# A change to a kernel

A Trainium2 kernel in raw Bass for eight cores. Each change is traced through the code before it is run; then its result is given, and at the end why.

## The inputs

From the reference program:

~~~python
D_MODEL = 1024
BATCH = 1
SEQ = 1024
DEPTH = 2
GRID_W = 64
CTX_LEN = 256
CONV_WIDTH = 512
CONV_K = 3
N_HEADS = 8
N_KV_HEADS = 2
GROUP = N_HEADS // N_KV_HEADS
HEAD_DIM = 64
ATTN_WIDTH = N_HEADS * HEAD_DIM
KV_WIDTH = N_KV_HEADS * HEAD_DIM
WINDOW = 128
BLOCK = 128
ROPE_THETA = 10000.0
ROPE_FREQS = HEAD_DIM // 4
EPS = 1e-6
NEG = -1e30
IN_COLS = 4 * CONV_WIDTH + 2 * ATTN_WIDTH + 2 * KV_WIDTH + 2 * D_MODEL
kernel_name = "hybrid_conv_swa_dit_block"
_drawn_inputs = setup_inputs
def setup_inputs(seed: int = 0) -> dict:
    key = jax.random.key(seed)
    ks = jax.random.split(key, 14)
    nrm = jax.random.normal
    f32 = jnp.float32
    return {
        "x": nrm(ks[0], (BATCH, SEQ, D_MODEL), f32),
        "c": nrm(ks[1], (BATCH, D_MODEL), f32),
        "ctx": nrm(ks[2], (BATCH, CTX_LEN, D_MODEL), f32),
        "c_ctx": nrm(ks[3], (D_MODEL,), f32),
        "norm_w": 1.0 + 0.02 * nrm(ks[4], (DEPTH, D_MODEL), f32),
        "w_mod": nrm(ks[5], (DEPTH, D_MODEL, 3 * D_MODEL), f32) * (0.5 * D_MODEL ** -0.5),
        "b_mod": 0.01 * nrm(ks[6], (DEPTH, 3 * D_MODEL), f32),
        "w_in": nrm(ks[7], (DEPTH, D_MODEL, IN_COLS), f32) * D_MODEL ** -0.5,
        "conv_w": nrm(ks[8], (DEPTH, CONV_K, CONV_WIDTH), f32) * CONV_K ** -0.5,
        "w_a_out": nrm(ks[9], (DEPTH, CONV_WIDTH, D_MODEL), f32) * CONV_WIDTH ** -0.5,
        "w_b_out": nrm(ks[10], (DEPTH, ATTN_WIDTH, D_MODEL), f32) * ATTN_WIDTH ** -0.5,
        "attn_sink": 0.5 * nrm(ks[11], (DEPTH, N_HEADS), f32),
        "w_o": nrm(ks[12], (DEPTH, D_MODEL, D_MODEL), f32) * D_MODEL ** -0.5,
        "final_norm_w": 1.0 + 0.02 * nrm(ks[13], (D_MODEL,), f32),
    }
def setup_inputs(seed=0):
    import zlib
    import numpy as np
    out = dict(_drawn_inputs(seed))
    spreads = {}
    factors = {'ctx': 5.613, 'norm_w': 7.302, 'b_mod': 6.476, 'attn_sink': 8.0, 'final_norm_w': 2.742}
    for name, (base, spread) in spreads.items():
        noise = np.random.default_rng([zlib.crc32(name.encode()), seed]).standard_normal(out[name].shape)
        drawn = base * np.exp(spread * noise) if base else spread * noise
        out[name] = __import__('jax').numpy.asarray(drawn.astype(out[name].dtype))
    for name, factor in factors.items():
        out[name] = (out[name] * factor).astype(out[name].dtype)
    return out
~~~

## The kernel

This version passes the check below. Parts that the changes do not touch are left out, as marked.

~~~python
import concourse.bass as bass
import numpy as np
from concourse import mybir
from contextlib import ExitStack
F32 = mybir.dt.float32
F32R = mybir.dt.float32r
BF16 = mybir.dt.bfloat16
ACT = mybir.ActivationFunctionType
ALU = mybir.AluOpType
AX = mybir.AxisListType
CORES = 8
D, SEQ, CTX, DEPTH, GRID_W = 1024, 1024, 256, 2, 64
CONV, CONV_K, HEADS, KV_HEADS, HD = 512, 3, 8, 2, 64
ATT, BLK, EPS, NEG = HEADS * HD, 128, 1e-6, -1e30
SCALE = HD ** -0.5
P = 128
KT = D // P
CT = CONV // P
PAIRS = HEADS // 2
BANK = 512
# ... lines 21 to 27 left out
WIN = 5 * BLK
LAT = 3 * BLK
MAIN = LAT + 2
OUTER = WIN - MAIN
HALF = OUTER // 2
STORE = MAIN + CTX
MIX = LAT + CTX
KEYS = WIN + CTX
CTX_BLK = WIN // BLK
OWN = 2 * BLK - HALF
V_C = 0
V_NW = V_C + 2 * KT
V_BM = V_NW + DEPTH * KT
V_CW = V_BM + DEPTH * 3 * KT
V_FN = V_CW + DEPTH * CONV_K * CT
# ... lines 43 to 45 left out
V_ALL = V_SEL + 2
RAW = 4
WS = 3
MORE = 2 * WS
BANKS = 4
EARLY = 2
XCHUNKS = 4
XK = KT // XCHUNKS
GROUPS, ROWS = 4, 32
CHUNK = KEYS // GROUPS
MID = 5
# ... lines 57 to 63 stand in the diff
        self.kind, self.layer, self.i, self.split = kind, layer, i, split
        self.parts = []
        self.raw = self.u = self.begins = self.ends = self.mod = None
    def ws(self):
        return self.u if self.u <= WS else (self.u - 1) % WS
# ... lines 69 to 72 left out
class Pair:
    def __init__(self, n, layer, tiles):
        self.n, self.layer, self.tiles = n, layer, tiles
        self.rows_after = self.sum_after = 0
    def early(self):
# ... lines 78 to 80 left out
        self.n, self.layer, self.pair, self.block = n, layer, pair, block
        lat = block < CTX_BLK
        self.keys = ([block - 1, block, block + 1] if lat else []) + [CTX_BLK, CTX_BLK + 1]
# ... lines 84 to 89 left out
        self.part = Part(2 * BLK)
class Plan:
    def __init__(self):
        self.items, self.tiles, self.pairs, self.steps = [], [], [], []
# ... lines 94 to 96 left out
    def new_tile(self, kind, layer, i, split=False):
# ... lines 98 to 106 left out
        if kind in "vk":
# ... lines 108 to 110 left out
        elif kind in ("wa", "wb"):
# ... lines 112 to 115 left out
        elif kind in ("wo", "wc"):
            spans = [(LAT, "h", 1, 0)] if kind == "wo" else [(CTX, "h", MAIN, LAT)]
        elif kind in ("C", "U"):
# ... lines 119 to 128 left out
    def build(self):
        it = self.items
        due = []
        for layer in range(DEPTH):
# ... lines 133 to 144 left out
            def fill(n):
                while n > 0 and (begun or todo):
                    if not begun:
                        kind, i = todo.pop(0)
                        begun.extend(self.tile(kind, layer, i))
                    slot = begun.pop(0)
                    if slot[1].kind == "Z" and not begun:
                        convolve()
                    it.append(slot)
                    if slot[1].kind == "U" and not begun:
                        conv.append(slot[1])
                    n -= 1 if slot[1].kind != "wa" or layer else 0.5
# ... lines 157 to 159 left out
            def modulate(n=1):
                for _ in range(n):
                    if not rows and firsts:
                        at, i = firsts.pop(0)
# ... lines 164 to 174 left out
            def queries(pair):
                slots = self.tile("q", layer, pair)
                return slots, [("stack", slots[0][1], n) for n in range(len(slots))]
            if layer == 0:
                k, v = self.tile("k", 0, 0), self.tile("v", 0, 0)
                slots, stacks = queries(0)
                keys = k[0][1]
                early = [self.pair(0, j, KT + j) for j in range(KT)]
                def rows_at(j):
                    return [("row", early[j], 0), ("row", early[j], 1)] if j < KT else []
                def summed(j):
                    return [("modsum", early[j]), ("modk", j), ("norm0", j)] if j < KT else []
# ... lines 187 to 205 stand in the diff
                v, k = self.tile("v", 1, 0), self.tile("k", 1, 0)
                qs = [queries(pair) for pair in range(3)]
                it += [wc[0], ("stat", 1, 0), wc[1], wc[2], ("rstd", 1, 0)]
                while due:
                    it.append(("modsum", due.pop(0)))
# ... lines 211 to 220 left out
                keys = k[0][1]
# ... lines 222 to 226 left out
            for pair in range(PAIRS):
                for block in blocks:
                    st = self.step(layer, pair, block)
                    it.append(("scores", st))
                    stacks = []
                    if layer and pair + 1 < PAIRS:
                        stacks = qs[pair + 1][1]
                    if layer == 0 and block == blocks[-1] and pair + 1 < PAIRS:
                        fill(len(begun))
                        slots, stacks = queries(pair + 1)
# ... lines 237 to 253 left out
            for i in range(KT // 2):
                for kind, j in (("gb", 2 * i), ("gb", 2 * i + 1)):
                    it += self.tile(kind, layer, j)
# ... lines 257 to 265 left out
            for j in range(KT):
                it += self.tile("wo", layer, j)
                if layer == 0:
                    modulate()
            if layer == 0:
# ... lines 271 to 277 stand in the diff
        for n, item in enumerate(self.items):
            if item[0] == "row":
                t = item[1].tiles[item[2]]
                t.mod, self.mods = self.mods, self.mods + 1
                t.begins = t.ends = n
# ... lines 283 to 291 left out
            if item[0] in ("slot", "av"):
# ... lines 293 to 299 left out
                else:
                    part.s, part.bank, part.turn = slots, ring % BANKS, ring // BANKS
                    slots, ring = slots + 1, ring + 1
            if item[0] == "slot":
                t, part = item[1], item[1].parts[item[2]]
                if t.kind in "kq" and (part.src == "o" or part.col != MAIN):
                    part.rope, ropes = ropes, ropes + 1
                if t.kind in ("Z", "zb"):
                    part.tanh, tanhs = tanhs, tanhs + 1
                    if item[2] == 0:
                        self.th_tiles.append(t)
# ... lines 311 to 329 stand in the diff
            self.low_after.setdefault(low, []).append(t)
            self.split_after.setdefault(after, []).append(t)
            t.begins = after
        self.tiles.sort(key=lambda t: t.begins)
        for n, t in enumerate(self.tiles):
            t.raw = n
        self.tables_after = max(t.raw for pair in self.pairs if pair.early() for t in pair.tiles)
        early = {t.raw for pair in self.pairs if pair.early() for t in pair.tiles}
        last_split = [[t for t in self.split if t.ws() == w][-1] for w in range(WS)]
# ... lines 339 to 354 stand in the diff
            if RAW <= t.slot < RAW + MORE and not before:
                self.raw_before[t.raw] = last_split[(t.slot - RAW) // 2]
# ... lines 357 to 362 stand in the diff
    def find(self, kind, layer, i):
        return next(t for t in self.tiles if (t.kind, t.layer, t.i) == (kind, layer, i))
def norm_parts(layer):
    if layer == 0:
        return [("x", 0, MAIN, 0), ("x", MAIN, CTX, MAIN), ("o", 0, OUTER, STORE)]
# ... lines 368 to 374 left out
def build(nc, plan, xs_in, xo_in, vec_in, cos_in, sin_in, mask_in, wt, out):
    stack = ExitStack()
    with stack:
        def sb(name, shape, dt=F32):
            return stack.enter_context(nc.sbuf_tensor(name, shape, dt))
# ... lines 380 to 387 left out
        ident, ident_b, ones = sb("ident", [P, P]), sb("ident_b", [P, P], BF16), sb("ones", [P, P])
        mask = sb("mask", [P, 6, BLK], BF16)
        cos_s, sin_s = sb("cos_s", [P, WIN]), sb("sin_s", [P, WIN])
        eps = sb("eps", [P, 1])
        vec = sb("vec", [P, V_ALL])
# ... lines 393 to 399 stand in the diff
        z0 = zone([("more", [P, MORE, KT * P], F32)], [("ws", [P, WS, 2, KT * P], F32R)])
        more, ws = z0["more"], z0["ws"]
        hS = sb("hS", [P, 2, KT, STORE], F32R)
        z6 = zone([("mid", [P, MID, KT * P], F32)],
                  [("kS", [P, 2, KV_HEADS, KEYS], F32R), ("v_all", [P, KEYS // BLK, KV_HEADS, P], F32R)])
        mid, kS, v_all = z6["mid"], z6["kS"], z6["v_all"]
        z5 = zone([("early", [P, EARLY, KT * P], F32)], [("szb", [P, PAIRS, MIX], F32)])
        early, szb = z5["early"], z5["szb"]
# ... lines 408 to 425 left out
        yS, xs, yf, h_own, x_own = (z1[n] for n in ("yS", "xs", "yf", "h_own", "x_own"))
        xo, vraw, k_raw, k_shuf, k_out, m = (z2[n] for n in ("xo", "vraw", "k_raw", "k_shuf", "k_out", "m"))
# ... lines 428 to 431 left out
        pp = stack.enter_context(nc.psum_tensor("pp", [P, BANKS, BANK], F32))
        pS = stack.enter_context(nc.psum_tensor("pS", [P, 3 * BANK], F32))
        pM = stack.enter_context(nc.psum_tensor("pM", [P, BANK], F32))
        def sem(name):
# ... lines 436 to 444 stand in the diff
        mm_done = sem("mm_done")
        slot_read = sems("slot_read", BANKS + 2)
# ... lines 447 to 454 stand in the diff
            sem(n) for n in ("rope_cos", "rope_shuf", "rope_sin", "rope_out", "st_hi", "st_lo"))
        v_turned, v_hi, v_lo = sem("v_turned"), sem("v_hi"), sem("v_lo")
        scores_done, mx_ready, negm_ready, sinkin_ready, exp_done, den_ready, rden_ready, p_ready = (
            sem(n) for n in ("scores_done", "mx_ready", "negm_ready", "sinkin_ready", "exp_done",
                             "den_ready", "rden_ready", "p_ready"))
        turn_done, pt_hi, pt_lo, half_ready, att_done = (
            sem(n) for n in ("turn_done", "pt_hi", "pt_lo", "half_ready", "att_done"))
        tanh_done, pads_zero, conv_step, y_hi, y_lo = (
            sem(n) for n in ("tanh_done", "pads_zero", "conv_step", "y_hi", "y_lo"))
        m_done, m_hi, x1_got, x_kept, xw_ready, out_ready, out_sent = (
            sem(n) for n in ("m_done", "m_hi", "x1_got", "x_kept", "xw_ready", "out_ready", "out_sent"))
# ... lines 466 to 470 left out
        def wait_summed(eng, part):
            eng.wait_ge(mm_done, part.s + 1)
# ... lines 473 to 480 left out
        def conv_cols(part, n):
            if n:
                return slice(part.pos, part.pos + part.w)
            at = part.pos and MAIN
# ... lines 485 to 499 left out
        def m_before(layer, d, n):
            return 2 * d + n if layer == 0 else 2 * KT + d
# ... lines 502 to 508 stand in the diff
            return 3 * k + part if layer == 0 else 3 * KT + part * KT + k
        def h_of(part):
            return hO if part.src == "o" else hS
        def squares(k):
# ... lines 513 to 520 stand in the diff
        def stat_before(layer):
            return sum(STATS[n] for n in range(layer))
        def raw_tile(t):
            if t.slot < RAW:
                return raw[:, t.slot]
# ... lines 526 to 537 left out
        def wait_split(eng, t):
            eng.wait_ge(w_lo[t.ws()], t.ws_turn())
# ... lines 540 to 553 left out
        x_av = {layer: [st for st in plan.steps if st.layer == layer][-1].part for layer in range(DEPTH)}
# ... lines 555 to 559 left out
        def rope_cols(t, part):
            at = MAIN if part.src == "o" else part.col
            return slice(at, at + part.w)
        def rope_places(t, part):
            if t.kind == "k":
                at = part.pos - CTX if part.src == "o" else part.pos
                places = [(k_raw, part.pos), (k_shuf, at), (k_out, at)]
            else:
                places = [(tensor, part.pos) for tensor in (q_raw, q_shuf, q_out)]
            if part.rope is None:
                places = places[:1]
            return [tensor[:, at:at + part.w] for tensor, at in places]
# ... lines 572 to 584 left out
        def runs(blocks):
            out_ = []
            for n, b in enumerate(blocks):
                if out_ and out_[-1][1] + out_[-1][2] == b:
                    out_[-1][2] += 1
                else:
                    out_.append([n, b, 1])
            return out_
        @block.sync
        def _(sp):
            def load(t):
# ... lines 596 to 605 stand in the diff
                k = slice(n * XK, (n + 1) * XK)
                sp.dma_start(xs[:, k], xs_in[:, k]).then_inc(x_got[n], 16)
                sp.dma_start(xo[:, k], xo_in[:, k]).then_inc(x_got[n], 16)
            for t in plan.tiles:
                load(t)
                if t.raw == plan.tables_after:
                    sp.dma_start(cos_s[:], cos_in).then_inc(tab_got, 16)
                    sp.dma_start(sin_s[:], sin_in).then_inc(tab_got, 16)
                    sp.dma_start(mask_f[:], mask_in).then_inc(tab_got, 16)
            for h in range(2):
                sp.wait_ge(out_ready, h + 1)
                k = slice(h * KT // 2, (h + 1) * KT // 2)
                sp.dma_start(out[:, k], h_own[:, k, 0:BLK]).then_inc(out_sent, 16)
            sp.wait_ge(out_sent, 32)
        @block.gpsimd
        def _(pool):
            for t, value in ((silu_p, 0.0), (ident, 0.0), (ident_b, 0.0), (ones, 1.0), (eps, EPS)):
                pool.memset(t[:], value).then_inc(const_ready, 1)
            pool.wait_ge(const_ready, 3)
            for mat in (ident, ident_b):
                pool.affine_select(out=mat[:], in_=mat[:], compare_op=ALU.not_equal, fill=1.0,
                                   base=0, pattern=[[-1, P]], channel_multiplier=1)\
                    .then_inc(const_ready, 1)
        @block.scalar
        def _(act):
            def split_after(n):
                for t in plan.split_after.get(n, []):
                    if t.ws_before() is not None:
                        wait_used(act, plan.split[t.ws_before()])
                    wait_raw(act, t)
# ... lines 636 to 642 stand in the diff
                wait_roped(t, part)
                if t.layer:
                    act.wait_ge(scores_done, steps_before(1, 0))
                    for before in plan.mid_last[:4]:
                        wait_raw_free(act, before)
                else:
                    wait_used(act, plan.split[WS])
# ... lines 650 to 664 left out
            def take_raw(t, part):
                wait_summed(act, part)
                if t.kind == "q" and q_before(t):
                    act.wait_ge(st_lo, q_before(t).parts[-1].stack + 1)
# ... lines 669 to 672 left out
            act.wait_ge(vec_got, 16)
            act.activation(silu_t[:], vec[:, V_C:V_C + 2 * KT], ACT.Tanh, scale=0.5).then_inc(silu_tanh, 1)
            act.preload_act_table(ACT.Sqrt)
            for at, item in enumerate(plan.items):
# ... lines 677 to 682 stand in the diff
                    act.activation(to[:, 0:STORE], xs[:, k, :], ACT.Square).then_inc(sq_ready, 1)
                    act.activation(to[:, STORE:KEYS], xo[:, k, :], ACT.Square).then_inc(sq_ready, 1)
                elif kind == "stat":
                    layer, n = item[1:]
                    a, w = stat_parts(1)[n] if layer else (0, CHUNK)
                    act.wait_ge(const_ready, 7)
                    act.wait_ge(sum_done, stat_before(layer) + n + 1)
                    act.activation(acc[:, a:a + w] if layer else grouped(), pS[:, n * BANK:n * BANK + w], ACT.Sqrt,
                                   bias=eps[:, 0:1], scale=1.0 / D).then_inc(rms_ready, 1)
                elif kind == "spread":
                    for h in range(2):
                        act.wait_ge(spread_done, h + 1)
                        act.activation(acc[:, 2 * h * CHUNK:2 * (h + 1) * CHUNK].rearrange("p (g t) -> p g t", g=2),
                                       pp[:, 2 * h:2 * h + 2, 0:CHUNK], ACT.Copy, scale=1.0 / ROWS)\
                            .then_inc(acc_ready, 1)
                elif kind == "table":
                    act.preload_act_table(ACT.Exp)
                elif kind == "own":
                    for k in range(KT):
                        act.wait_ge(own_t, k + 1)
                        act.activation(h_own[:, k, :], h_own[:, k, :], ACT.Identity,
                                       bias=modv[:, 1, k, 0:1]).then_inc(own_ready, 1)
                elif kind == "row":
                    pair, e = item[1:]
                    if e:
# ... lines 708 to 716 stand in the diff
                        act.wait_ge(xn_ready, norm_before(0, part, k) + 1)
                        act.activation((hS if name == "x" else hO)[:, 0, k, col:col + w], hf[:, part, 0:w],
# ... lines 719 to 725 stand in the diff
                        act.activation(x_own[:], x1[:, :, OWN:OWN + BLK], ACT.Copy).then_inc(x_kept, 1)
                    _, col, w, _ = norm_parts(layer)[part]
                    s = 1 if col == MAIN else 0
                    for k in range(k0, k1):
# ... lines 730 to 733 left out
                        act.activation(hS[:, 0, k, col:col + w], h, ACT.Identity, bias=shift)\
                            .then_inc(hh_ready, 1)
# ... lines 736 to 814 left out
                elif kind == "scores":
# ... lines 816 to 820 left out
                    for h in range(2):
                        act.activation(prob[:, h, 0:st.W], pS[:, h * st.W:(h + 1) * st.W], ACT.Exp,
                                       bias=negm[:, b, h:h + 1], scale=SCALE,
# ... lines 824 to 852 left out
                elif kind == "final":
                    act.wait_ge(sum_done, stat_before(2) + 1)
                    act.activation(acc[:, 0:BLK], pS[:, 0:BLK], ACT.Sqrt, bias=eps[:, 0:1], scale=1.0 / D)\
                        .then_inc(rms_ready, 1)
                split_after(at)
        @block.vector
        def _(dve):
            def rope(t, part):
                before, shuf, after = rope_places(t, part)
                dve.wait_ge(tab_got, 48)
                wait_read(dve, part)
                dve.tensor_tensor(after, before, cos_s[:, rope_cols(t, part)], ALU.mult).then_inc(rope_cos, 1)
# ... lines 865 to 877 stand in the diff
                    for a, b, n in key_cols(t, part):
                        for g in range(KV_HEADS):
                            own = slice(g * HD, (g + 1) * HD)
# ... lines 881 to 893 left out
            def low(t):
# ... lines 895 to 907 left out
            def lowered(layer, part, k, h):
                name, col, w, _ = norm_parts(layer)[part]
                s = 1 if col == MAIN else 0
                to = hS if name == "x" else hO
# ... lines 912 to 916 left out
            def convolve(t):
# ... lines 918 to 932 left out
                elif layer or i:
                    split = ya_before(CT if layer else i)
                    dve.wait_ge(y_lo, split)
                    dve.wait_ge(y_hi, split)
                w = BLK if layer else STORE
                for tap in range(CONV_K):
                    at = V_CW + (layer * CONV_K + tap) * CT + i
# ... lines 940 to 942 left out
                    else:
                        dve.scalar_tensor_tensor(out=cv[:, 0:w], in0=cu[:, tap:tap + w],
                                                 scalar=vec[:, at:at + 1], in1=cv[:, 0:w],
                                                 op0=ALU.mult, op1=ALU.add).then_inc(conv_step, 1)
                    dve.wait_ge(conv_step, conv_at(layer, i, tap + 2))
# ... lines 948 to 953 stand in the diff
                                     in0=silu_t[:].rearrange("p (s k) -> p s k", s=2), scalar=1.0,
                                     in1=vec[:, V_C:V_C + 2 * KT].rearrange("p (s k) -> p s k", s=2),
                                     op0=ALU.add, op1=ALU.mult).then_inc(silu_ready, 1)
# ... lines 957 to 978 stand in the diff
                            dve.wait_ge(hl_ready, norm_before(0, part, k - 1) + 1)
                        scaled(0, part, k, hf[:, part])
                        if k == part == 0:
                            low(plan.split[0])
                    lowered(0, 0, k, hf[:, 0])
                    if k:
                        dve.wait_ge(hl_ready, norm_before(0, 2, k - 1) + 1)
# ... lines 986 to 988 left out
                    if k == KT - 1:
                        dve.wait_ge(hl_ready, 3 * KT)
# ... lines 991 to 996 left out
                elif kind == "modv":
                    layer, t0, t1 = item[1:]
                    first = layer * 3 * KT + t0
# ... lines 1000 to 1007 left out
                    last.then_inc(modv_ready, 1)
                    dve.wait_ge(modv_ready, group)
                    if layer:
# ... lines 1011 to 1015 left out
                        last.then_inc(moda_ready, 1)
                    if item[3] == 3 * KT:
                        g = modv[:, layer, 2 * KT:3 * KT, 0:1 if layer else 2]
                        dve.tensor_scalar(g, g, 0.25, None, ALU.mult).then_inc(modg_ready, 1)
                elif kind == "rstd":
                    layer, n = item[1:]
# ... lines 1022 to 1028 stand in the diff
                        dve.scalar_tensor_tensor(out=h_own[:, k, :], in0=x1[:, k, c],
                                                 scalar=mod_a[:, 1, k, 0:1], in1=acc[:, c],
# ... lines 1031 to 1037 stand in the diff
                        if part * KT + k >= 4:
                            dve.wait_ge(hl_ready, n - 3)
                        scaled(layer, part, k, hf1[:, n % 4])
# ... lines 1041 to 1043 left out
                elif kind == "slot":
# ... lines 1045 to 1057 left out
                    elif t.kind in ("Z", "zb"):
# ... lines 1059 to 1063 left out
                        to = th[:, c] if t.kind == "Z" else szb[:, t.i, mix(part)]
# ... lines 1065 to 1072 left out
                    elif t.kind == "B":
# ... lines 1074 to 1076 left out
                        to = yf[:, t.i, :] if layer else cv[:, c]
# ... lines 1078 to 1200 left out
        def _(pe):
# ... lines 1202 to 1224 left out
            def project(t, n):
# ... lines 1226 to 1235 left out
                for k in range(kts):
# ... lines 1237 to 1239 left out
                    if t.split:
                        a = {"h": hS, "o": hO, "y": yS}[part.src]
                        hi, lo = halves(t, 0)[:, at:at + P], halves(t, 1)[:, at:at + P]
# ... lines 1243 to 1265 left out
            for item in plan.items:
# ... lines 1267 to 1280 left out
                elif kind == "modsum":
                    pair = item[1]
                    pe.wait_ge(rows_kept, pair.n + 1)
                    wait(pe, modv_ready, pair.sum_after)
                    for e, t in enumerate(pair.tiles):
                        at = 2 * (t.layer * 3 * KT + t.i)
                        last = pe.matmul(pM[:, at:at + 2], rows_s[:, e * P:(e + 1) * P], vec[:, V_SEL:V_SEL + 2],
                                         start=True, stop=True)
                    last.then_inc(mod_done, 1)
# ... lines 1290 to 1296 stand in the diff
                elif kind == "spread":
                    pe.wait_ge(rstd_ready, 1)
                    for g in range(GROUPS):
                        rows = slice(g * ROWS, (g + 1) * ROWS)
                        last = pe.matmul(pp[:, g, 0:CHUNK], ones[rows, :], grouped()[rows, :], start=True, stop=True)
                        if g % 2:
                            last.then_inc(spread_done, 1)
                elif kind == "first":
                    kind, k = item[1:]
# ... lines 1306 to 1320 stand in the diff
                    layer, n = item[1:]
                    a, w = stat_parts(layer)[n]
                    pe.wait_ge(sq_added, added_before(0, KT, n))
                    pe.wait_ge(pt_lo, next(st for st in plan.steps if st.layer == layer).rounds0)
                    pe.matmul(pS[:, n * BANK:n * BANK + w], ones[:], acc[:, a:a + w],
                              start=True, stop=True).then_inc(sum_done, 1)
# ... lines 1327 to 1329 left out
                elif kind == "vturn":
# ... lines 1331 to 1335 left out
                    for r in range(V_ROUNDS[layer]):
                        for n, b in enumerate(blocks[4 * r:4 * r + 4]):
                            at = r * BANK + n * BLK
# ... lines 1339 to 1361 left out
                elif kind == "turn":
                    st = item[1]
                    pe.wait_ge(p_ready, 2 * st.n + 2)
                    for r in range(st.rounds):
                        for t in range(2 * r, min(2 * r + 2, len(st.keys))):
                            for h in range(2):
                                at = (2 * t + h) * BLK
# ... lines 1369 to 1420 left out
    plan = Plan()
# ... lines 1422 to 1428 left out
        kind, layer, i = t.kind, t.layer, t.i
        if kind in ("wa", "wb"):
# ... lines 1431 to 1441 left out
    for core in range(CORES):
        win = padded[core * BLK:core * BLK + WIN]
        main = np.concatenate([win[HALF:HALF + MAIN], ctx[0]])
        outer = np.concatenate([win[:HALF], win[HALF + MAIN:]])
        cos_t, sin_t = rope_tables(core)
        vec = np.concatenate([channels(a) for a in (c, c_ctx, norm_w, b_mod, conv_w, final_norm_w)]
                             + [np.broadcast_to(attn_sink.reshape(1, -1), (P, DEPTH * HEADS)), edges(core), row_places()],
                             axis=1)
# ... lines 1450 to 1456 left out
~~~

## The check

Each version is built for the chip and then run in the instruction-level simulator with its race detector on. The run must end, and the outputs must be finite and agree with the reference within bounds. A version can fail by a data race, a semaphore race, a deadlock, NaN or inf, wrong values, a read of memory that it has not written, or a refusal by the build. The simulator fills memory that was never written with NaN and refuses most reads of bytes that still belong to an earlier tile.

## Change 1, to the kernel above

~~~diff
--- before.py
+++ after.py
@@ -57,7 +57,7 @@
 class Part:
     def __init__(self, w, src=None, col=None, pos=None):
         self.w, self.src, self.col, self.pos = w, src, col, pos
-        self.rope = self.rotated = self.stack = None
+        self.rope = self.stack = None
         self.off, self.frees, self.turn = 0, True, 0
 class Tile:
     def __init__(self, kind, layer, i, split):
@@ -187,19 +187,21 @@
                 def first(kind, j):
                     return [("first", kind, j)]
                 it += [("square", j) for j in range(KT)]
-                it += [("stat", 0, 0), ("rstd", 0, 0), ("spread",)]
-                it += rows_at(0) + summed(0) + first("k", 0) + rows_at(1) + summed(1)
-                it += first("v", 0) + first("k", 1) + first("v", 1) + first("q", 0) + rows_at(2) + first("q", 1)
-                it += summed(2) + rows_at(3)
-                for j in range(2, KT):
-                    it += first("k", j) + summed(j + 1) + rows_at(j + 2) + first("v", j) + first("q", j)
-                it += [("table",)] + k + v + slots
+                it += [("stat", 0, 0), ("rstd", 0, 0), ("table",)] + rows_at(0) + [("spread",)] + summed(0) + rows_at(1)
+                it += first("k", 0) + summed(1) + first("v", 0) + rows_at(2) + first("k", 1) + summed(2)
+                it += first("v", 1) + rows_at(3) + first("k", 2) + summed(3) + first("v", 2) + first("q", 0)
+                it += rows_at(4) + first("q", 1) + summed(4) + first("k", 3) + first("q", 2) + first("v", 3)
+                it += rows_at(5) + first("q", 3)
+                for j in range(4, KT):
+                    it += summed(j + 1) + first("k", j)
+                    it += first("v", j) + rows_at(j + 2) + first("q", j) if j < KT - 1 else first("q", j) + first("v", j)
+                it += k + slots + v + [("stack", keys, 0)]
                 fill(1)
+                it.append(("stack", keys, 1))
+                fill(1)
+                it += [("stack", keys, 2), ("vturn", 0)] + stacks
+                fill(3)
                 modulate()
-                it.append(("vturn", 0))
-                fill(1)
-                it += stacks + [("stack", keys, n) for n in range(3)]
-                fill(3)
                 blocks, n_fill = [1, 2, 3, CTX_BLK, CTX_BLK + 1], (2, 1)
             else:
                 wc = [self.tile("wc", 0, j)[0] for j in range(KT)]
@@ -271,7 +273,7 @@
                 modulate(2 * len(firsts) + len(rows))
         it.append(("final",))
     def number(self):
-        slots = ring = ropes = rotated = stacks = splits = tanhs = 0
+        slots = ring = ropes = stacks = splits = tanhs = 0
         self.mods_before = {}
         self.th_tiles = []
         self.raw_before = {}
@@ -311,19 +313,24 @@
             if item[0] == "stack":
                 part = item[1].parts[item[2]]
                 part.stack, stacks = stacks, stacks + 1
-                if part.rope is not None:
-                    part.rotated, rotated = rotated, rotated + 1
         self.split = [t for t in self.tiles if t.split]
         for t in self.split:
             t.u, splits = splits, splits + 1
         self.split_after, self.low_after = {}, {}
-        at = {item[0:1] + (item[1].n,) if item[0] == "modsum" else item: n for n, item in enumerate(self.items)
-              if item[0] in ("modsum", "modk", "norm0")}
-        opening = [(at["modsum", 0], None), (at["modsum", 1], at["modk", 1]), (at["norm0", 1], at["norm0", 1]),
-                   (at["norm0", 5], at["norm0", 5])]
+        at = {}
+        for n, item in enumerate(self.items):
+            if item[0] == "modsum":
+                at["modsum", item[1].n] = n
+            elif item[0] in ("modk", "norm0"):
+                at[item] = n
+            elif item[0] == "stack" and item[1].layer == 0 and item[1].i == 0:
+                at["stack", item[1].kind, item[2]] = n
+        placed = [(at["modk", 0], None), (at["norm0", 0], at["norm0", 0]), (at["norm0", 2], at["norm0", 2]),
+                  (at["norm0", 6], at["norm0", 6]), (at["stack", "k", 0], at["stack", "k", 0]),
+                  (at["stack", "k", 2], at["stack", "k", 2]), (at["stack", "q", 1], at["stack", "q", 1])]
         for t in self.split:
-            if t.u <= WS:
-                after, low = opening[t.u]
+            if t.u < len(placed):
+                after, low = placed[t.u]
             else:
                 after = self.split[t.ws_before()].ends
                 low = next(n for n in range(after + 1, len(self.items)) if self.items[n][0] in ("slot", "norm"))
@@ -339,16 +346,21 @@
         attended = max(n for n, item in enumerate(self.items) if item[0] == "av" and item[1].layer == 0)
         keyed = next(n for n, item in enumerate(self.items)
                      if item[0] == "vturn" and item[1] or item[0] == "stack" and (item[1].kind, item[1].layer) == ("k", 1))
+        self.attended = attended
         users = [[] for _ in range(RAW + MORE + EARLY + MID)]
-        free = [-1] * RAW + [last_split[n // 2].ends for n in range(MORE)] + [-1] * EARLY + [attended] * MID
+        free = [-1] * RAW + [last_split[n // 2].ends for n in range(MORE)] + [-1] * (EARLY + MID)
         for t in self.tiles:
             def allowed(slot):
                 if RAW <= slot < RAW + MORE:
                     return last_split[(slot - RAW) // 2].raw < t.raw
                 if slot >= RAW + MORE + EARLY:
-                    return t.begins > attended and t.ends < keyed
+                    soon = t.begins < self.split[WS].begins or slot >= RAW + MORE + EARLY + 2
+                    return t.raw in early and soon or t.begins > attended and t.ends < keyed
                 return slot < RAW or t.raw in early
-            t.slot = min(filter(allowed, range(RAW + MORE + EARLY + MID)), key=lambda slot: free[slot])
+            def order(slot):
+                late = slot >= RAW + MORE + EARLY and t.raw not in early
+                return max(free[slot], attended) if late else free[slot], slot if t.raw not in early else -slot
+            t.slot = min(filter(allowed, range(RAW + MORE + EARLY + MID)), key=order)
             free[t.slot] = t.begins if t.split else t.ends
             before = users[t.slot]
             self.raw_before[t.raw] = before[-1] if before else None
@@ -357,6 +369,8 @@
             t.raw_use = len(before)
             before.append(t)
         self.mid_last = [users[n][-1] for n in range(RAW + MORE + EARLY, RAW + MORE + EARLY + MID)]
+    def after_attention(self, t, before):
+        return t.begins > self.attended and (before is None or before.begins < self.attended)
     def last(self, kind, layer, i=None):
         return [t for t in self.tiles if t.kind == kind and t.layer == layer
                 and i in (None, t.i)][-1].parts[-1]
@@ -393,7 +407,7 @@
         silu_t, silu_p = sb("silu_t", [P, 2 * KT]), sb("silu_p", [P, KT, ROWS])
         rows_s = sb("rows_s", [P, 2 * P])
         modv, mod_a = sb("modv", [P, DEPTH, 3 * KT, 2]), sb("mod_a", [P, DEPTH, KT, 2])
-        nsink = sb("nsink", [P, DEPTH * HEADS])
+        nsink, nw_b = sb("nsink", [P, DEPTH * HEADS]), sb("nw_b", [P, 2, KT])
         mx, negm, sinkin, sinkexp, rsum, rden = (
             sb(n, [P, 2, 2]) for n in ("mx", "negm", "sinkin", "sinkexp", "rsum", "rden"))
         raw = sb("raw", [P, RAW, KT * P])
@@ -436,9 +450,9 @@
             return stack.enter_context(nc.semaphore(name))
         def sems(name, n):
             return [sem(f"{name}{i}") for i in range(n)]
-        const_ready, vec_got, tab_got, silu_tanh, silu_ready, mask_ready, nsink_ready = (
+        const_ready, vec_got, tab_got, silu_tanh, silu_ready, mask_ready, nsink_ready, half_bias = (
             sem(n) for n in ("const_ready", "vec_got", "tab_got", "silu_tanh", "silu_ready",
-                             "mask_ready", "nsink_ready"))
+                             "mask_ready", "nsink_ready", "half_bias"))
         x_got = sems("x_got", XCHUNKS)
         raw_got = sems("raw_got", RAW + MORE + EARLY + MID)
         w_hi, w_lo = sem("w_hi"), sems("w_lo", WS + 1)
@@ -447,8 +461,8 @@
         row_done, rows_kept, mod_done, modv_ready, moda_ready, modg_ready, own_t, own_ready = (
             sem(n) for n in ("row_done", "rows_kept", "mod_done", "modv_ready", "moda_ready", "modg_ready",
                              "own_t", "own_ready"))
-        sq_ready, sq_used, sq_added, sum_done, rms_ready, rstd_ready, spread_done, acc_ready = (
-            sem(n) for n in ("sq_ready", "sq_used", "sq_added", "sum_done", "rms_ready", "rstd_ready",
+        sq_ready, sqv_ready, sq_used, sq_added, sum_done, rms_ready, rstd_ready, spread_done, acc_ready = (
+            sem(n) for n in ("sq_ready", "sqv_ready", "sq_used", "sq_added", "sum_done", "rms_ready", "rstd_ready",
                              "spread_done", "acc_ready"))
         xn_ready, hh_ready, hl_ready = (sem(n) for n in ("xn_ready", "hh_ready", "hl_ready"))
         rope_cos, rope_shuf, rope_sin, rope_out, st_hi, st_lo = (
@@ -502,7 +516,7 @@
         def sq_before(layer, j, n):
             if layer < 0:
                 return 2 * j + n
-            return 2 * KT + (2 * layer + n) * KT + j
+            return 2 * KT - 2 + (2 * layer + n) * KT + j
         def added_before(layer, j, n):
             return (KT - 1) * (2 * layer + n) + max(j - 1, 0)
         def norm_before(layer, part, k):
@@ -513,8 +527,6 @@
             return acc if k % 3 == 2 else sq[:, k % 3]
         def grouped():
             return sq[:, 1, CHUNK:2 * CHUNK]
-        def moda_count(layer, k):
-            return k + 1 if layer == 0 else KT + 1
         def rows_of(pair):
             return pS[:, 2 * BANK:2 * BANK + 2 * P] if pair.early() else pM[:, P:3 * P]
         STATS = {0: 1, 1: 2, 2: 1}
@@ -596,10 +608,10 @@
                 before = plan.raw_before[t.raw]
                 if RAW <= t.slot < RAW + MORE and before:
                     wait_used(sp, before)
+                elif t.slot >= RAW + MORE + EARLY and plan.after_attention(t, before):
+                    wait_summed(sp, x_av[0])
                 elif before:
                     wait_raw_free(sp, before)
-                elif t.slot >= RAW + MORE + EARLY:
-                    wait_summed(sp, x_av[0])
                 sp.dma_start(raw_tile(t), wt[t.raw]).then_inc(raw_got[t.slot], 16)
             sp.dma_start(vec[:], vec_in).then_inc(vec_got, 16)
             for n in range(XCHUNKS):
@@ -636,7 +648,7 @@
                     act.activation(halves(t, 0), raw_tile(t), ACT.Copy).then_inc(w_hi, 1)
             def wait_roped(t, part):
                 if part.rope is not None:
-                    act.wait_ge(rope_out, part.rotated + 1)
+                    act.wait_ge(rope_out, part.rope + 1)
                 else:
                     wait_read(act, part)
             def stack_k(t, part):
@@ -677,6 +689,8 @@
                 kind = item[0]
                 if kind == "square":
                     k = item[1]
+                    if k == KT - 1:
+                        continue
                     act.wait_ge(x_got[k // XK], 32)
                     to = squares(k)
                     wait(act, sq_used, k - 2)
@@ -708,9 +722,17 @@
                         act.wait_ge(row_done, pair.tiles[1].mod + 1)
                         wait(act, mod_done, pair.n)
                         act.activation(rows_s[:], rows_of(pair), ACT.Copy).then_inc(rows_kept, 1)
+                elif kind == "modk":
+                    k = item[1]
+                    act.wait_ge(mod_done, plan.mods_before[item])
+                    act.wait_ge(half_bias, 2)
+                    act.activation(modv[:, 0, k, :], pM[:, 2 * k:2 * k + 2], ACT.Identity,
+                                   bias=vec[:, V_BM + k:V_BM + k + 1], scale=0.5)
+                    act.activation(mod_a[:, 0, k, :], pM[:, 2 * (KT + k):2 * (KT + k) + 2], ACT.Identity,
+                                   bias=nw_b[:, 1, k:k + 1], scale=nw_b[:, 0, k:k + 1]).then_inc(modv_ready, 1)
                 elif kind == "norm0":
                     k = item[1]
-                    act.wait_ge(moda_ready, moda_count(0, k))
+                    act.wait_ge(modv_ready, k + 1)
                     for part in range(3):
                         name, col, w, _ = norm_parts(0)[part]
                         s = 1 if col == MAIN else 0
@@ -719,7 +741,7 @@
                                        ACT.Identity, bias=modv[:, 0, k, s:s + 1]).then_inc(hh_ready, 1)
                 elif kind == "norm":
                     layer, part, k0, k1 = item[1:]
-                    act.wait_ge(moda_ready, moda_count(layer, 0))
+                    act.wait_ge(moda_ready, 1)
                     if layer:
                         wait_summed(act, plan.last("wc" if part else "wo", 0))
                     if (layer, part) == (1, 1):
@@ -865,13 +887,12 @@
                 dve.stream_shuffle(shuf, before, list(range(16, 32)) + list(range(16))).then_inc(rope_shuf, 1)
                 dve.wait_ge(rope_shuf, part.rope + 1)
                 dve.tensor_tensor(shuf, shuf, sin_s[:, rope_cols(t, part)], ALU.mult).then_inc(rope_sin, 1)
+                dve.wait_ge(rope_cos, part.rope + 1)
+                dve.wait_ge(rope_sin, part.rope + 1)
+                dve.tensor_tensor(after, after, shuf, ALU.add).then_inc(rope_out, 1)
             def stack_low(t, part):
                 if part.rope is not None:
-                    _, shuf, after = rope_places(t, part)
-                    dve.wait_ge(rope_cos, part.rope + 1)
-                    dve.wait_ge(rope_sin, part.rope + 1)
-                    dve.tensor_tensor(after, after, shuf, ALU.add).then_inc(rope_out, 1)
-                    dve.wait_ge(rope_out, part.rotated + 1)
+                    dve.wait_ge(rope_out, part.rope + 1)
                 dve.wait_ge(st_hi, part.stack + 1)
                 r = roped(t, part)
                 if t.kind == "k":
@@ -948,6 +969,9 @@
             dve.wait_ge(vec_got, 16)
             dve.tensor_scalar(nsink[:], vec[:, V_SINK:V_SINK + DEPTH * HEADS], -1.0, None, ALU.mult)\
                 .then_inc(nsink_ready, 1)
+            dve.tensor_scalar(nw_b[:, 0, :], vec[:, V_NW:V_NW + KT], 0.5, None, ALU.mult).then_inc(half_bias, 1)
+            dve.scalar_tensor_tensor(out=nw_b[:, 1, :], in0=vec[:, V_BM + KT:V_BM + 2 * KT], scalar=1.0,
+                                     in1=vec[:, V_NW:V_NW + KT], op0=ALU.add, op1=ALU.mult).then_inc(half_bias, 1)
             dve.wait_ge(silu_tanh, 1)
             dve.wait_ge(const_ready, 1)
             dve.scalar_tensor_tensor(out=silu_p[:, :, 0:2].rearrange("p k s -> p s k"),
@@ -957,22 +981,16 @@
             dve.wait_ge(silu_ready, 1)
             for at, item in enumerate(plan.items):
                 kind = item[0]
-                if kind == "modk":
+                if kind == "square" and item[1] == KT - 1:
                     k = item[1]
-                    dve.wait_ge(mod_done, plan.mods_before[item])
-                    for t in (k, KT + k):
-                        last = dve.scalar_tensor_tensor(
-                            out=modv[:, 0, t, :], in0=pM[:, 2 * t:2 * t + 2], scalar=0.5,
-                            in1=vec[:, V_BM + t:V_BM + t + 1].broadcast_to([P, 2]), op0=ALU.mult, op1=ALU.add)
-                    last.then_inc(modv_ready, 1)
-                    dve.wait_ge(modv_ready, k + 1)
-                    dve.scalar_tensor_tensor(
-                        out=mod_a[:, 0, k, :], in0=modv[:, 0, KT + k, :], scalar=1.0,
-                        in1=vec[:, V_NW + k:V_NW + k + 1].broadcast_to([P, 2]), op0=ALU.add, op1=ALU.mult)\
-                        .then_inc(moda_ready, 1)
+                    dve.wait_ge(x_got[k // XK], 32)
+                    to = squares(k)
+                    dve.wait_ge(sq_used, k - 2)
+                    dve.tensor_tensor(to[:, 0:STORE], xs[:, k, :], xs[:, k, :], ALU.mult).then_inc(sqv_ready, 1)
+                    dve.tensor_tensor(to[:, STORE:KEYS], xo[:, k, :], xo[:, k, :], ALU.mult).then_inc(sqv_ready, 1)
                 elif kind == "norm0":
                     k = item[1]
-                    dve.wait_ge(moda_ready, moda_count(0, k))
+                    dve.wait_ge(modv_ready, k + 1)
                     for part in range(2):
                         dve.wait_ge(acc_ready, part + 1)
                         if k:
@@ -1022,7 +1040,7 @@
                     a, w = stat_parts(1)[n]
                     reciprocal(layer, n, acc[:, a:a + w] if layer else grouped())
                 elif kind == "own":
-                    dve.wait_ge(moda_ready, moda_count(1, 0))
+                    dve.wait_ge(moda_ready, 1)
                     dve.wait_ge(rstd_ready, stat_before(1) + 1)
                     c = slice(OWN - 1, OWN + BLK + 1)
                     for k in range(KT):
@@ -1031,7 +1049,7 @@
                                                  op0=ALU.mult, op1=ALU.mult).then_inc(own_t, 1)
                 elif kind == "norm":
                     layer, part, k0, k1 = item[1:]
-                    dve.wait_ge(moda_ready, moda_count(layer, 0))
+                    dve.wait_ge(moda_ready, 1)
                     dve.wait_ge(rstd_ready, stat_before(layer) + part + 1)
                     for k in range(k0, k1):
                         n = norm_before(layer, part, k)
@@ -1290,7 +1308,11 @@
                 elif kind == "square":
                     k = item[1]
                     for g in range(GROUPS):
-                        pe.wait_ge(sq_ready, sq_before(-1, k, int((g + 1) * CHUNK > STORE)) + 1)
+                        outer = int((g + 1) * CHUNK > STORE)
+                        if k == KT - 1:
+                            pe.wait_ge(sqv_ready, outer + 1)
+                        else:
+                            pe.wait_ge(sq_ready, sq_before(-1, k, outer) + 1)
                         last = pe.matmul(pS[g * ROWS:(g + 1) * ROWS, 0:CHUNK], ones[:, 0:ROWS],
                                          squares(k)[:, g * CHUNK:(g + 1) * CHUNK], start=(k == 0), stop=(k == KT - 1))
                     last.then_inc(sum_done if k == KT - 1 else sq_used, 1)
@@ -1306,15 +1328,18 @@
                     t = plan.find(kind, 0, 0)
                     if k == 0:
                         pe.wait_ge(acc_ready, 2)
-                        wait_split(pe, t)
+                        pe.wait_ge(w_hi, t.u + 1)
                     for n, part in enumerate(t.parts):
-                        pe.wait_ge(hl_ready, norm_before(0, n, k) + 1)
+                        pe.wait_ge(hh_ready, norm_before(0, n, k) + 1)
                         o = src(part)
                         a, c = h_of(part), slice(part.col, part.col + part.w)
                         hi, lo = (halves(t, x)[:, k * P:(k + 1) * P] for x in range(2))
                         pe.matmul(o, hi, a[:, 0, k, c], start=(k == 0 and n < 2), stop=False, skip_group_check=True)
-                        pe.matmul(o, hi, a[:, 1, k, c], start=False, stop=False, skip_group_check=True)
-                        last = pe.matmul(o, lo, a[:, 0, k, c], start=False, stop=(k == KT - 1), skip_group_check=True)
+                        if k == n == 0:
+                            wait_split(pe, t)
+                        pe.matmul(o, lo, a[:, 0, k, c], start=False, stop=False, skip_group_check=True)
+                        pe.wait_ge(hl_ready, norm_before(0, n, k) + 1)
+                        last = pe.matmul(o, hi, a[:, 1, k, c], start=False, stop=(k == KT - 1), skip_group_check=True)
                         if k == KT - 1 and part.frees:
                             last.then_inc(mm_done, 1)
                 elif kind == "stat" and item[1]:
~~~

### Trace

**Step 1. Hunks in order.**
- `Part` drops `rotated`, and `number` drops its counter.
- The layer 0 opening items are reordered: "table" moves up, q slots precede v slots, and k stacks precede "vturn" and q stacks.
- `placed` gives positions to the first seven split tiles, u = 0..6.
- Slot choice lets early row tiles use `mid`, which shares its zone with `kS` and `v_all`. `after_attention` is new.
- `nw_b` (64 bytes per partition), `half_bias` and `sqv_ready` are new, and `sq_before` shifts by 2.
- `moda_count` goes; `moda_ready` now counts layer 1 only.
- SP picks its wait by `after_attention`.
- "modk" moves from DVE to ACT. The square of k = 7 moves from ACT to DVE.
- The rope's last add moves from `stack_low` into `rope`.
- "first" on PE waits for hi halves first and lo halves later.

**Step 2. Square k = 7.** `squares(7)`: 7 % 3 = 1, so `sq[:, 1]`, last used by k = 4. DVE does `dve.wait_ge(sq_used, k - 2)`, that is 5, and PE increments `sq_used` once for each of k = 0..4 by then. Is `xs` loaded? `x_got[3]` at 32 covers both DMAs. PE waits `sqv_ready` 1 or 2, and DVE increments it in that order. ACT now makes 14 `sq_ready` increments, and `2 * KT - 2` = 14. The buffer next receives `grouped()` from ACT after `sum_done`, which PE raises at k = 7. The counts agree.

**Step 3. modk on ACT.** The old value was (0.5·p + b + 1)·nw. The new one is p·(0.5·nw) + (b + 1)·nw, with `nw_b[:, 0]` and `nw_b[:, 1]` built from `V_NW` and `V_BM + KT`, both layer 0. They are equal. `nw_b` is written by two DVE instructions, each raising `half_bias`; ACT waits for 2. Scale and bias are `[P, 1]` pointers, which the Trainium skill's ScalarE page allows, and ACT may read PSUM.

The first activation carries no increment. ACT is strict FIFO by the PSUM page, and the second activation's completion raises `modv_ready`, so `norm0` on ACT and DVE waits k + 1 for both results. Is `modv[:, 0, KT + k]` still read, although nobody writes it? The printed readers take index k and the range from 2·KT; "modv" starts at an unprinted `t0`.

**Step 4. Two engines on `modv_ready`.** ACT raises it eight times, then DVE raises it in "modv". Can DVE's increment stand in for one of ACT's? DVE passes `dve.wait_ge(modv_ready, k + 1)` with k = 7 at `norm0` 7 before any later "modv", so all eight have landed. `moda_ready` then gets its first increment under `if layer:`, and the waits are 1. This closes.

**Step 5. The bank of `pM`.** PE's next modsum could collide with ACT's read. It holds `wait(pe, modv_ready, pair.sum_after)`; the computation of `sum_after` is left out, but the number of increments per modk is unchanged. A later non-early row writing `pM[:, P:3P]` comes after `first` k = 7, which waits on `hl_ready` of norm0 7, behind ACT's modk 7.

**Step 6. Opening order and deadlock.** Rows 0..7 each follow the previous modsum: rows 1 after summed 0, rows 2 after summed 1, rows 5 after summed 4, rows 6 in trip j = 4 after summed 5, rows 7 in trip 5. The single `rows_s` is guarded by `wait(act, mod_done, pair.n)`. Each kind receives k = 0..7 in ascending order: k0 v0 k1 v1 k2 v2 q0 q1 k3 q2 v3 q3, then the loop. The conditional expression takes its whole sum on each side, so trip 7 issues k, q, v.

Slots now go k, q, v. `mm_done` is raised at k = 7 in the order k, q, v, so `part.s` matches the increments.

**Step 7. Split positions.** `placed` runs modk0, norm0 0, norm0 2, norm0 6, stack k0, stack k2, stack q1: ascending, so `w_hi` counts u in order. k's low half is made inside DVE's norm0 0, after ACT's split at modk0. PE's `first` k0 waits `w_hi` 1, then `wait_split` before the first lo product; later parts reuse that order. q's split at norm0 2 precedes `first("q", 0)`. The hl product comes last, after `hl_ready`, and carries the stop. `start=(k == 0 and n < 2)` is untouched.

**Step 8. Does stack k0 deadlock?** ACT does `wait_used(act, plan.split[WS])` at stack k0, and the fills holding split 3 come after it in the list. PE has no printed work for "stack", so it runs on to those fills. Their ring banks were held by k parts, whose slots ACT handles before stack k0. Split 3's halves were made at norm0 6. PE finishes split 3 and ACT continues. No cycle shows.

**Step 9. `mid` sharing.** `kS` takes 3584 floats, covering slots 0 to 3.5; `v_all` covers the rest. Split 3's halves location is left out, but `slot >= RAW + MORE + EARLY + 2` marks `mid` 0 and 1 as the pair kept for tiles beginning before norm0 6. Rows 6 precede norm0 6 and rows 7 follow it, so rows 7 may only use `mid` 2..4. Before ACT's split write, ACT has passed `row_done` for rows 0..6; before its `kS` writes at stack k0 it has passed it for rows 7.

After layer 0's attention the first DMA into a slot has an early `before`: `before.begins < self.attended` is true, so SP waits `x_av[0]`. Early tiles chained in `mid` fall to `wait_raw_free(before)`. `order` ranks late tiles by at least `attended`. It holds.

**Step 10. Rope.** The add waits `rope_cos` and `rope_sin` at part.rope + 1 and raises `rope_out` in rope order. Both readers now wait part.rope + 1. `q_raw` reuse still waits on `st_lo` in `take_raw`. Stack numbers change to k0..2, q0..1, set by item order; the scores' waits are left out.

**Step 11. q before v.** ACT can write q's raw buffer while PE still reads `hO` in `first` v 7. The zone of the q buffers and of `hO` is left out, so an alias can neither be shown nor excluded. `k_raw` against `xo` closes: ACT's norm0 7 waits `xn_ready` for part 2 before the k slots.

**Step 12. Weighing.** No printed line gives a fault. The riskiest new access is the early row tile in `mid` under `kS`, closed by `act.wait_ge(row_done, pair.tiles[1].mod + 1)` ahead of stack k0 on ACT. The residue is the unprinted zones and waits, where a race would be the likeliest failure. The forecast is a pass.

Verdict before the run: it passes the check (chance of passing: 77 in 100).

### Result

The version passed the check. It also gave the right result on a Trainium2 chip.

## Why change 1 passed

A near version failed with a data race:

~~~text
PsumBankConflict: PSUM bank conflict (core 0): Activation READ(pS) and the earlier PE WRITE(pS) both use PSUM bank 4, partitions 0-31, and nothing orders them: the earlier instruction is PE instruction #369 and engine Activation is only synchronized with PE instructions through #360.
Prior Instruction I-4302 :  PE Matmult out=[dt.float32@pS_set:[[1536, 128], [1, 384]]] in=[dt.float32r@hS_set+9631:[[10272, 128], [1, 384]], dt.float32r@ws_set+4992:[[6144, 128], [1, 128]]] start_tensor_calc=False stop_tensor_calc=True tile_size=(128, 128) tile_position=(0, 0)  update:S[mm_done]++1
[cut]
~~~

From that version to this one:

~~~diff
--- before.py
+++ after.py
@@ -194,5 +194,6 @@
                 it += rows_at(5) + first("q", 3)
                 for j in range(4, KT):
-                    it += summed(j + 1) + first("k", j) + first("v", j) + rows_at(j + 2) + first("q", j)
+                    it += summed(j + 1) + first("k", j)
+                    it += first("v", j) + rows_at(j + 2) + first("q", j) if j < KT - 1 else first("q", j) + first("v", j)
                 it += k + slots + v + [("stack", keys, 0)]
                 fill(1)
~~~

The riskiest place is the order of the last `first` items against the slot order. `mm_done` is one counter: a wait for `part.s + 1` does not name whose increment meets it. `part.s` follows `it += k + slots + v`, so k's parts, then q's, then v's. PE raises `mm_done` only at `k == KT - 1`. The last trip must therefore finish k, q, v, which `else first("q", j) + first("v", j)` ensures.

The near version finished k, v, q. Its named write fits q: hS offset 9631 = 5136 + 7·642 + 1 (low half, k = 7, column 1), and ws offset 4992 = 2·2048 + 896 (slot 2, high half, k = 7). ACT's wait for q's first part was met by a v increment. At three matmuls per part and likely three v parts, #360 ends v's first part and #369 ends q's first. So nothing ordered ACT's read of `pS` in bank 4 behind PE's last write of that part.

The rule comes from the code's counting and the message. The PSUM page adds that two engines in one bank and quadrant collide. The near version on a chip: not run. This version was right there.

The trace in hindsight. Step 6 decided it: "`mm_done` is raised at k = 7 in the order k, q, v, so `part.s` matches the increments." That is the condition the near version broke. Step 12 nevertheless named the row tiles in `mid` as the riskiest access, while the near failure lay in step 6's order.

Steps 3, 5, 8, 9, 10 and 11 leaned on left-out lines: the `t0` at which "modv" starts, `sum_after`, ring banks, the place of split 3's halves, the scores' waits and the zone of the q buffers. The pass settles these for the simulated program, including step 11's doubt about q's raw buffer against `hO`. The right chip result agrees with it, though one right run does not show that nothing is unordered.

To carry over. When a change reorders work whose completions share one counting semaphore, list the order of the increments beside the order in which the waits were numbered, at the trip that actually increments, here the last.
